# A change to a kernel

A Trainium2 kernel in raw Bass. Each change is traced through the code before it is run; then its result is given, and at the end why.

## The inputs

From the reference program:

~~~python
D_MODEL = 1024
BATCH = 1
SEQ = 512
DEPTH = 1
HEAD_DIM = 64
MOBA_HEADS = 8
MOBA_BLOCK = 256
MOBA_TOPK = 3
SWA_Q_HEADS = 8
SWA_KV_HEADS = 2
SWA_WINDOW = 128
N_REL_BUCKETS = 32
REL_MAX_DISTANCE = 2048
D_FF = 4 * D_MODEL
Q_CHUNK = 128
NORM_EPS = 1e-6
MOBA_WIDTH = MOBA_HEADS * HEAD_DIM
SWA_Q_WIDTH = SWA_Q_HEADS * HEAD_DIM
SWA_KV_WIDTH = SWA_KV_HEADS * HEAD_DIM
N_ATTN_HEADS = MOBA_HEADS + SWA_Q_HEADS
IN_WIDTH = 3 * MOBA_WIDTH + SWA_Q_WIDTH + 2 * SWA_KV_WIDTH + 2 * D_MODEL
kernel_name = "hybrid_moba_swa_gated_block"
_drawn_inputs = setup_inputs
def setup_inputs(seed: int = 0) -> dict:
    key = jax.random.key(seed)
    ks = jax.random.split(key, 20)
    f32 = jnp.float32
    nrm = lambda k, shape, s: jax.random.normal(k, shape, f32) * s
    return {
        "x": nrm(ks[0], (BATCH, SEQ, D_MODEL), 1.0),
        "rel_bias": nrm(ks[1], (N_REL_BUCKETS, N_ATTN_HEADS), 0.5),
        "g_mix": 1.0 + nrm(ks[2], (DEPTH, D_MODEL), 0.02),
        "w_in": nrm(ks[3], (DEPTH, D_MODEL, IN_WIDTH), D_MODEL ** -0.5),
        "b_gate": nrm(ks[4], (DEPTH, 2 * D_MODEL), 0.02),
        "q_norm_a": 1.0 + nrm(ks[5], (DEPTH, HEAD_DIM), 0.02),
        "k_norm_a": 1.0 + nrm(ks[6], (DEPTH, HEAD_DIM), 0.02),
        "q_norm_b": 1.0 + nrm(ks[7], (DEPTH, HEAD_DIM), 0.02),
        "k_norm_b": 1.0 + nrm(ks[8], (DEPTH, HEAD_DIM), 0.02),
        "sinks": nrm(ks[9], (DEPTH, SWA_Q_HEADS), 0.5),
        "w_branch_a": nrm(ks[10], (DEPTH, MOBA_WIDTH, D_MODEL), MOBA_WIDTH ** -0.5),
        "w_branch_b": nrm(ks[11], (DEPTH, SWA_Q_WIDTH, D_MODEL), SWA_Q_WIDTH ** -0.5),
        "w_out": nrm(ks[12], (DEPTH, D_MODEL, D_MODEL), D_MODEL ** -0.5),
        "g_ffn": 1.0 + nrm(ks[13], (DEPTH, D_MODEL), 0.02),
        "w_ff1": nrm(ks[14], (DEPTH, D_MODEL, D_FF), D_MODEL ** -0.5),
        "w_ff2": nrm(ks[15], (DEPTH, D_FF, D_MODEL), D_FF ** -0.5),
    }
def setup_inputs(seed=0):
    import zlib
    import numpy as np
    out = dict(_drawn_inputs(seed))
    spreads = {}
    factors = {'g_mix': 8.0,
     'b_gate': 8.0,
     'q_norm_a': 8.0,
     'k_norm_a': 8.0,
     'q_norm_b': 8.0,
     'k_norm_b': 8.0,
     'sinks': 29.841,
     'g_ffn': 8.669}
    for name, (base, spread) in spreads.items():
        noise = np.random.default_rng([zlib.crc32(name.encode()), seed]).standard_normal(out[name].shape)
        drawn = base * np.exp(spread * noise) if base else spread * noise
        out[name] = __import__('jax').numpy.asarray(drawn.astype(out[name].dtype))
    for name, factor in factors.items():
        out[name] = (out[name] * factor).astype(out[name].dtype)
    return out
~~~

## The kernel

This version passes the check below. Parts that the changes do not touch are left out, as marked.

~~~python
import numpy as np
import concourse.bass as bass
from concourse import mybir
from contextlib import ExitStack
D, S, HD, DFF = 1024, 512, 64, 4096
P = 128
KT = D // P
QT = S // P
NBUCKET, MAXDIST, WINDOW = 32, 2048, 128
EPS = 1e-6
MASK = -1e30
NH = 16
N_QKV, N_GATE, N_BRANCH, N_OUT = 18, 16, 8, 8
G_GATE = N_QKV
G_BRANCH = G_GATE + N_GATE
G_OUT = G_BRANCH + N_BRANCH
G_FF = G_OUT + N_OUT
CHUNKS, TILES = 8, 4
N_FF = CHUNKS * TILES
G_DOWN = G_FF + N_FF
N_SLABS = G_DOWN + N_FF
# ... lines 22 to 27 stand in the diff
QKV_KIND = ["va"] * N_VA + ["k", "q", "q", "q", "q"] + ["k", "q"] * 4 + ["v"]
QKV_TILE = [None] * N_VA + [0, 1, 2, 3, 4] + [5, 9, 6, 10, 7, 11, 8, 12] + [0]
FIRST_A = 9
Y_B, Y_A = 1, 9
C_MIX, C_FFN, C_BGATE, C_NORM, C_SINK, N_PAR = 0, 8, 16, 32, 36, 44
T_A, T_B, N_TAB = 0, 640, 1024
B11, B12, B21, B22 = range(4)
PRODUCTS = 7
X_BANK, Z_BANK, Y_BANK = 0, 2, 4
BANK_OF = [X_BANK, Z_BANK, Y_BANK, X_BANK, Z_BANK, Y_BANK, Z_BANK]
READ_LAST = [3, 6, 5, 0, 1, 2, 4]
OPENS = (0, 1, 2)
SUM_OF = [None, 1, 3, 0, 3, 1, 2]
SLOT = [0, 1, 2, 3, 0, 1, 2]
FREED_BY = [4, 5, 6, 3, 0, 1, 2]
# ... lines 43 to 47 left out
LAST_T_UNITS, LAST_B_UNITS = (1, 6), (0, 2, 3, 4, 5)
STEPS = 4 * NH // 2
def norm_column(slab):
    return C_NORM + (0 if slab < FIRST_A else 2) + (QKV_KIND[slab] == "q")
def build(nc, x_t, slabs, params, table, onehot, tab_dram, out):
    F32, R = mybir.dt.float32, mybir.dt.float32r
    ALU, ACT = mybir.AluOpType, mybir.ActivationFunctionType
    ctx = ExitStack()
    with ctx:
        def sb(name, shape, dt):
            return ctx.enter_context(nc.sbuf_tensor(name, shape, dt))
        def two(name, shape):
            at = nc.sbuf_base
            first = sb(name, shape, R)
            return first, nc.alloc_sbuf_tensor_at(name + "_again", shape, F32, offset=at)
# ... lines 63 to 69 stand in the diff
        qk_lo, qk_lo_again = two("qk_lo", [P, 13, S])
        v_parts = sb("v_parts", [P, 5, D], R)
        vb_parts = v_parts[:, 0, :].rearrange("p (r a d) -> p r a d", r=QT, a=4)
        va_parts = v_parts[:, 1:5, :].rearrange("p j n -> p (j n)").rearrange(
            "p (r t a d) -> p r t a d", r=QT, t=4, a=4)
        va_hi_part = [va_parts[:, r, :, :, :].rearrange("p t a d -> p (t a) d")[:, 0::2, :] for r in range(QT)]
        va_lo_part = [va_parts[:, r, :, :, :].rearrange("p t a d -> p (t a) d")[:, 1::2, :] for r in range(QT)]
        store = sb("store", [P, 16, S], F32)
        pt_hi = sb("pt_hi", [P, QT, S], R)
        pt_lo, pt_lo_again = two("pt_lo", [P, QT, S])
        y_both = sb("y_both", [P, S], F32)
        probs = sb("probs", [P, 4, S], F32)
        bias_m = sb("bias_m", [P, 4, S], F32)
        r_all = sb("r_all", [P, S], F32)
        ident = sb("ident", [P, P], F32)
        ones = sb("ones", [P, 1], F32)
        head_ones = pt_lo[:, 1, 0:P]
        par = sb("par", [P, N_PAR], F32)
        softmax = sb("softmax", [P, 3, 8], F32)
# ... lines 89 to 120 left out
        slab_2, slab_3 = (G_FF + 2) % WS, (G_FF + 3) % WS
        last_from = unit_from[:6] + [raw_b[B11]]
        last_hi = [unit_hi[0], w_hi[:, slab_2, :], w_hi[:, slab_3, :], unit_hi[3], unit_hi[1], unit_hi[2], unit_hi[0]]
        last_lo = [unit_lo[0], w_lo[:, slab_2, :], w_lo[:, slab_3, :], unit_lo[3], unit_lo[1], unit_lo[2], unit_lo[0]]
        def w_slot(k, c):
            return last_hi[k] if isinstance(c, int) and c == CHUNKS - 1 and k in (1, 2) else None
        def unit_at(k, c):
            if isinstance(c, int) and c == CHUNKS - 1:
# ... lines 129 to 135 left out
        a11, a12, a21, a22 = u_block(0, 0), u_block(1, 0), u_block(0, 1), u_block(1, 1)
        s_2, s_3 = halves(x_lo_again[:, 7, :]), halves(x_hi_again[:, 7, :])
        s_4 = halves(y_both[:, :])
        u_from = [a11, s_2, a21, a12, s_3, s_4, a22]
        sums = [[store[:, 8 + 2 * (m + 2 * (j // 2)) + j % 2, :] for m in range(2)] for j in range(4)]
        common = [pt_lo_again[:, 2 + m, :] for m in range(2)]
        x1_rows = store[:, 8:16, :].rearrange("p (t a) n -> p t (a n)", a=2)
        ms2, r2 = softmax[:, 0, 0:QT], softmax[:, 1, 0:QT]
        arrived = [sem(f"slab_arrived{i}") for i in range(RAW)]
        x_arrived = [sem(f"x_arrived{i}") for i in range(KT)]
        par_arrived = sem("par_arrived")
        tab_arrived = sem("tab_arrived")
        tab_stored = sem("tab_stored")
        bias_arrived = [sem(f"bias_arrived{i}") for i in range(4)]
        out_stored = sem("out_stored")
# ... lines 151 to 156 stand in the diff
        xsq_ready, xsum_ready = sem("xsq_ready"), sem("xsum_ready")
        va_hi_ready, va_lo_ready = sem("va_hi_ready"), sem("va_lo_ready")
        r_col_ready = sem("r_col_ready")
        xsum_hi_ready, xsum_lo_ready = sem("xsum_hi_ready"), sem("xsum_lo_ready")
        first_arrived = [sem("first_arrived0"), sem("first_arrived1")]
        first_ready = sem("first_ready")
        rest_ready = sem("rest_ready")
        ms_done, ms_ready, r_root_ready, r_ready = (sem(n) for n in ("ms_done", "ms_ready", "r_root_ready", "r_ready"))
        tab_done, tab_copied = sem("tab_done"), sem("tab_copied")
        hot_ready, tabw_hi_ready, tabw_lo_ready = sem("hot_ready"), sem("tabw_hi_ready"), sem("tabw_lo_ready")
        pre_ready, pre_v_ready = sem("pre_ready"), sem("pre_v_ready")
        sq_ready, ss_done, ss_read = sem("sq_ready"), sem("ss_done"), sem("ss_read")
        sq_lo_ready = sem("sq_lo_ready")
        root_ready, fix_ready = sem("root_ready"), sem("fix_ready")
        qk_hi_ready, qk_lo_ready = sem("qk_hi_ready"), sem("qk_lo_ready")
# ... lines 172 to 176 left out
        pv_done, y_part_ready, y_sum_ready = sem("pv_done"), sem("y_part_ready"), sem("y_sum_ready")
        y_hi_ready, y_lo_ready = sem("y_hi_ready"), sem("y_lo_ready")
        gate_ready = sem("gate_ready")
        part_ready, m_ready = sem("part_ready"), sem("m_ready")
        m_hi_ready, m_lo_ready = sem("m_hi_ready"), sem("m_lo_ready")
        x2_arrived = [sem(f"x2_arrived{i}") for i in range(KT)]
        x1_hi_ready, x1_lo_ready = sem("x1_hi_ready"), sem("x1_lo_ready")
        x1t_done, x1_rows_ready = sem("x1t_done"), sem("x1_rows_ready")
        ms2_ready, r2_ready = sem("ms2_ready"), sem("r2_ready")
        relu_ready, u_ready, s_ready = sem("relu_ready"), sem("u_ready"), sem("s_ready")
        u_hi_ready, u_lo_ready = sem("u_hi_ready"), sem("u_lo_ready")
        b_arrived = [sem(f"b_arrived{i}") for i in range(4)]
        t_ready, t_lo_ready, b_lo_ready = sem("t_ready"), sem("t_lo_ready"), sem("b_lo_ready")
        unit_hi_ready = sem("unit_hi_ready")
# ... lines 191 to 196 stand in the diff
            return sum(kind == "v" for kind in QKV_KIND[:slab])
        def read(g):
            return g - N_QKV + 1
        def acc(g):
            return bank[(0, 1, 2, 6, 7)[g % 5]]
        def is_v(g):
            return QKV_KIND[g] == "v"
        N_QK, N_V = qk_count(N_QKV), v_count(N_QKV)
        LAST_Q, LAST_V = N_QKV - 2, N_QKV - 1
        def ss_bank(n):
            return bank[3 + n % 2] if n < N_QK - 1 else acc(LAST_Q - 2)
        def va_tile(r):
            return acc(r)[:, :].rearrange("p (h d) -> p h d", h=2 * N_VA)
        def key_tiles(i, qt):
# ... lines 211 to 262 left out
        def unit_count(k, c):
            order = LAST_UNITS if isinstance(c, int) and c == CHUNKS - 1 else range(PRODUCTS)
# ... lines 265 to 269 left out
        def freed_count(k, c):
            by = (LAST_FREED_BY if isinstance(c, int) and c == CHUNKS - 1 else FREED_BY)[k]
# ... lines 272 to 274 left out
        def tokens(j, m):
            return m + 2 * (j // 2)
        HALVES = [slice(0, S // 2), slice(S // 2, S)]
        def factor(j, m):
            t = tokens(j, m)
            return r2[:, t:t + 1]
        def load_first(engine, g):
            engine.dma_start(w_raw[:, g, 0:FIRST * P], slabs[g][:, 0:FIRST * P]).then_inc(first_arrived[g], 16)
        def load_rest(engine, g):
            engine.dma_start(w_raw[:, g, FIRST * P:D], slabs[g][:, FIRST * P:D]).then_inc(arrived[g], 16)
        block = ctx.enter_context(nc.Block())
        @block.sync
        def _(sp):
            def load_slab(g):
                if g >= RAW:
# ... lines 290 to 295 stand in the diff
            def load_bias(i):
                if i >= 4:
                    sp.wait_ge(max_ready, 8 * (i // 2 - 1))
                else:
                    sp.wait_ge(tab_stored, 16)
                at, n = (T_B, 2 * P) if i < 8 else (T_A, S)
                src = bass.AP(tensor=tab_dram.tensor, offset=i * N_TAB + at, ap=[[1, P], [1, n]])
                sp.dma_start(bias_m[:, i % 4, 0:n], src).then_inc(bias_arrived[i % 4], 16)
            sp.dma_start(par[:, :], params).then_inc(par_arrived, 16)
            for k in range(KT):
                if k == 4:
                    load_first(sp, 1)
                    load_rest(sp, 1)
                sp.dma_start(store[:, k, :], x_t[k]).then_inc(x_arrived[k], 16)
            sp.dma_start(hot, onehot).then_inc(tab_arrived, 16)
            sp.dma_start(tabw[0:NBUCKET, :], table).then_inc(tab_arrived, 16)
            def load_down(b, src):
                sp.dma_start(raw_b[b], src).then_inc(b_arrived[b], 16)
            def slab_of(c, g):
                if isinstance(c, int):
                    return slabs[c * TILES + g]
                at = sp.snap(c * TILES + g)
                return slabs[bass.ds(at, 1)].rearrange("a p n -> (a p) n")
            for g in range(2, G_FF + AHEAD):
                if g == 16:
                    sp.wait_ge(tab_copied, 2)
                    sp.dma_start(tab_dram, tab).then_inc(tab_stored, 16)
                if g == 17:
                    for i in range(4):
                        load_bias(i)
                if g >= G_GATE + 7 and (g - G_GATE - 3) % 2 == 0 and g - G_GATE - 3 < NH:
                    load_bias(g - G_GATE - 3)
                    load_bias(g - G_GATE - 2)
                if G_BRANCH + 6 <= g < G_OUT + 6:
                    n = g - G_BRANCH - 6
                    sp.wait_ge(acc_read, read(G_BRANCH + n))
                    sp.dma_start(store[:, n, :], x_t[n]).then_inc(x2_arrived[n], 16)
                if G_OUT + 5 <= g < G_OUT + 9:
                    if g == G_OUT + 5:
                        sp.wait_ge(max_ready, 2 * STEPS)
                        sp.wait_ge(slab_done, G_OUT)
                    b = (B11, B12, B22, B21)[g - G_OUT - 5]
                    load_down(b, slabs[G_DOWN + b])
# ... lines 339 to 345 stand in the diff
                sp.wait_ge(done, count)
                load_down(b, src)
            def loads(c, ups):
                for j in ups:
                    load_up(j, c)
                reload(B11, product_done, product_count(2, 1, c), c)
                reload(B12, product_done, product_count(4, 1, c), c)
                reload(B22, b_lo_ready, c * 3 + 3, c)
                reload(B21, t_lo_ready, c * 4 + 4, c)
            with sp.Fori(0, CHUNKS - 2) as c:
                loads(c, range(AHEAD, AHEAD + TILES))
            loads(CHUNKS - 2, [AHEAD])
            def store_part(count, j, m, part):
                sp.wait_ge(out_ready, count)
                at = slice(S * (j % 2) + part.start, S * (j % 2) + part.stop)
                sp.dma_start(out[tokens(j, m)][:, at], sums[j][m][:, part]).then_inc(out_stored, 16)
# ... lines 362 to 365 left out
            sp.wait_ge(out_stored, 16 * 9)
        @block.gpsimd
        def _(pool):
# ... lines 369 to 373 left out
            pool.wait_ge(w_hi_ready, 1)
            pool.tensor_scalar(w_hi[:, 0, FIRST * P:D], w_raw[:, 0, FIRST * P:D], 1.0, 0.0,
                               ALU.mult, ALU.add).then_inc(w_hi_ready, 1)
            def split_lo(g, count):
                pool.wait_ge(w_hi_ready, count)
                pool.tensor_tensor(w_lo[:, g % WS, :], w_raw[:, g % RAW, :],
                                   w_hi[:, g % WS, :].bitcast(F32), ALU.subtract).then_inc(w_lo_ready, 1)
            def qk_split_lo(g):
                t, n = QKV_TILE[g], qk_count(g)
                pool.wait_ge(qk_hi_ready, n + 1)
                pool.tensor_tensor(qk_lo[:, t, :], pre[n % 2], qk_hi[:, t, :].bitcast(F32),
                                   ALU.subtract).then_inc(qk_lo_ready, 1)
# ... lines 386 to 391 left out
            def y_lo(p):
                pool.wait_ge(y_hi_ready, p + 1)
                pool.tensor_tensor(qk_lo[:, y_tile(p), :], y_both[:, :], qk_hi[:, y_tile(p), :].bitcast(F32),
                                   ALU.subtract).then_inc(y_lo_ready, 1)
            pool.wait_ge(w_lo_ready, 3)
            for s in range(4, G_GATE + 2):
                split_lo(s, s + 3)
                if s - 4 >= N_VA:
                    qk_split_lo(s - 4)
            for step in range(STEPS + 1):
                if step >= 1:
                    normalise(step - 1)
                if step == 4:
                    qk_split_lo(LAST_Q)
                if step >= 3 and step % 2:
                    s = G_GATE + 2 + (step - 3) // 2
                    split_lo(s, s + 3)
                if step >= 8 and step % 4 == 0:
# ... lines 410 to 419 stand in the diff
                pool.tensor_tensor(low, from_, high.bitcast(F32), ALU.subtract).then_inc(b_lo_ready, 1)
            def chunk_lows(c):
                down_lo(0, c)
                up_lo(3, c)
                up_lo(4, c)
                down_lo(3, c)
                up_lo(5, c)
                up_lo(6, c)
                down_lo(5, c)
            def last_lows(c):
                down_lo(0, c)
                up_lo(3, c)
                pool.wait_ge(s_ready, c * 4 + 4)
                down_lo(2, c)
                pool.wait_ge(u_lo_ready, u_count(2, c))
                down_lo(3, c)
# ... lines 436 to 442 stand in the diff
        def _(act):
            def split_hi(g, c=0):
                act.wait_ge(arrived[g % RAW], 16 * (g // RAW + 1) + c * (16 * TILES // RAW))
                if g >= WS:
                    act.wait_ge(slab_done, c * TILES + (g - WS + 1))
                act.activation(w_hi[:, g % WS, :], w_raw[:, g % RAW, :], ACT.Copy).then_inc(w_hi_ready, 1)
            def hi_part(g, part, loaded):
                act.wait_ge(loaded, 16)
                act.activation(w_hi[:, g, part], w_raw[:, g, part], ACT.Copy).then_inc(w_hi_ready, 1)
            load_first(act, 0)
            act.preload_act_table_set("natural_log_exp_and_others")
            load_rest(act, 0)
            act.wait_ge(par_arrived, 16)
            for k in range(KT):
                if k == 0:
                    hi_part(0, slice(0, FIRST * P), first_arrived[0])
                if k == 4:
                    act.wait_ge(w_hi_ready, 2)
                    hi_part(1, slice(0, FIRST * P), first_arrived[1])
                    hi_part(1, slice(FIRST * P, D), arrived[1])
                act.wait_ge(x_arrived[k], 16)
                act.activation(x_hi[:, k, :], store[:, k, :], ACT.Copy,
                               scale=par[:, C_MIX + k:C_MIX + k + 1]).then_inc(x_hi_ready, 1)
# ... lines 466 to 477 left out
            def power(out_, square, in_, ready, count):
                act.activation(out_, in_, ACT.Ln).then_inc(ready, 1)
                act.wait_ge(ready, count - 2)
                act.activation(out_, out_, ACT.Exp, scale=-0.5).then_inc(ready, 1)
                act.wait_ge(ready, count - 1)
                act.activation(square, out_, ACT.Square).then_inc(ready, 1)
            def qkv_hi(g):
# ... lines 485 to 488 left out
                act.activation(qk_hi[:, t, :], pre[n % 2], ACT.Copy).then_inc(qk_hi_ready, 1)
            def v_hi(g):
                act.wait_ge(vt_done, v_count(g) + 1)
                act.activation(vb_parts[:, :, 0::2, :],
                               bank[5][:, :].rearrange("p (t e d) -> p t e d", t=QT, e=2),
                               ACT.Copy).then_inc(v_hi_ready, 1)
# ... lines 495 to 500 left out
            def va_hi(r):
                act.wait_ge(slab_done, N_VA)
                act.wait_ge(r_col_ready, QT)
                act.activation(va_hi_part[r], va_tile(r), ACT.Copy,
                               scale=r_col[:, r:r + 1]).then_inc(va_hi_ready, 1)
# ... lines 506 to 512 left out
            def table_hi():
                act.wait_ge(tab_arrived, 32)
                act.wait_ge(const_ready, 3)
                act.activation(tabw_hi, tabw, ACT.Copy).then_inc(tabw_hi_ready, 1)
                for h in range(2):
                    act.activation(hot_r[h], hot[:, S * h:S * h + S], ACT.Copy).then_inc(hot_ready, 1)
# ... lines 519 to 528 left out
            def exps(step):
                for u, i, e, qt in units(step):
                    n = P * key_tiles(i, qt)[1]
                    if i < 8:
                        if u >= 4:
                            act.wait_ge(pt_done, u - 3)
                        act.activation(probs[:, u % 4, n:n + 1], par[:, C_SINK + i:C_SINK + i + 1],
                                       ACT.Copy).then_inc(sink_ready, 1)
# ... lines 537 to 539 left out
                    act.activation(probs[:, u % 4, 0:n], probs[:, u % 4, 0:n], ACT.Exp, scale=-1.0,
                                   bias=neg[:, u % 8:u % 8 + 1],
                                   accum_out=den[:, u % 8:u % 8 + 1]).then_inc(exp_ready, 1)
            def probs_t_hi(step):
                for u, i, e, qt in units(step):
                    keys = key_columns(i, qt)
                    act.wait_ge(pt_done, u + 1)
                    act.activation(pt_hi[:, slot(u), keys], bank[5 + e][:, keys], ACT.Copy).then_inc(pt_hi_ready, 1)
# ... lines 548 to 552 left out
            def y_parts(p):
                for i in (2 * p, 2 * p + 1):
# ... lines 555 to 557 left out
                    act.activation(y_part(i), y_bank(i % 2)[HD:P, :], ACT.Copy).then_inc(y_part_ready, 1)
            def y_hi(p):
                act.wait_ge(y_sum_ready, 2 * p + 2)
                act.activation(qk_hi[:, y_tile(p), :], y_both[:, :], ACT.Copy).then_inc(y_hi_ready, 1)
# ... lines 562 to 584 left out
            for n in range(N_BRANCH):
# ... lines 586 to 589 left out
                act.activation(x_hi[:, n, :], tmp_a, ACT.Copy).then_inc(m_hi_ready, 1)
            def x1_rows_copy(n):
                act.wait_ge(x1t_done, n + 1)
                act.activation(x1_rows[:, :, P * n:P * n + P], bank[n % 5][:, :].rearrange("p (t n) -> p t n", t=QT),
                               ACT.Copy).then_inc(x1_rows_ready, 1)
            for n in range(N_OUT):
                split_hi(G_OUT + n + 2)
                act.wait_ge(acc_read, read(G_OUT + n))
                act.activation(qk_hi[:, n, :], store[:, n, :], ACT.Copy,
                               scale=par[:, C_FFN + n:C_FFN + n + 1]).then_inc(x1_hi_ready, 1)
                if n:
                    x1_rows_copy(n - 1)
            def relu(j, c):
                act.wait_ge(slab_done, c * TILES + (G_FF + j + 1))
                act.activation(u_raw[:, j % TILES, :], bank[7 - j % 2][:, :], ACT.Relu).then_inc(relu_ready, 1)
            def square(j, c):
                act.wait_ge(relu_ready, c * TILES + (j + 1))
                u = u_raw[:, j % TILES, :]
                act.activation(u, u, ACT.Square).then_inc(u_ready, 1)
            def down_hi(k, c):
                from_, high, _ = unit_at(k, c)
                if k in T_UNITS:
                    act.wait_ge(t_ready, c * 4 + {1: 2, 2: 1, 4: 3, 6: 4}[k])
                else:
                    act.wait_ge(b_arrived[{0: B11, 3: B21, 5: B22}[k]], c * 16 + 16)
                if high is w_slot(k, c):
                    act.wait_ge(slab_done, c * TILES + (G_FF + k + 2))
                else:
                    act.wait_ge(product_done, freed_count(k, c))
                act.activation(high, from_, ACT.Copy).then_inc(unit_hi_ready, 1)
            def u_part_hi(k, c):
                if k in (1, 2, 4, 5):
                    act.wait_ge(s_ready, c * 4 + {4: 1, 2: 2, 1: 3, 5: 4}[k])
# ... lines 623 to 628 stand in the diff
            def chunk(c, first=False):
                down_hi(0, c)
                down_hi(1, c)
# ... lines 632 to 637 stand in the diff
                    mean_squares(0)
                    mean_squares(1)
# ... lines 640 to 645 stand in the diff
                if first:
                    mean_squares(2)
                    mean_squares(3)
                relu(3, c)
                square(3, c)
# ... lines 651 to 657 stand in the diff
                square(4, c)
                down_hi(5, c)
                down_hi(6, c)
            def last_chunk(c):
# ... lines 662 to 667 stand in the diff
                square(2, c)
                u_part_hi(0, c)
                down_hi(1, c)
                u_part_hi(4, c)
                relu(3, c)
                square(3, c)
                down_hi(2, c)
                for k in (1, 2, 3):
                    u_part_hi(k, c)
                down_hi(4, c)
                u_part_hi(5, c)
                down_hi(5, c)
                u_part_hi(6, c)
                down_hi(6, c)
            relu(0, 0)
            split_hi(G_FF + 2)
            square(0, 0)
            x1_rows_copy(KT - 1)
            chunk(0, first=True)
            with act.Fori(1, CHUNKS - 1) as c:
                chunk(c)
            last_chunk(CHUNKS - 1)
        @block.vector
        def _(dve):
            dve.memset(ones[:, :], 1.0 / D).then_inc(const_ready, 1)
# ... lines 693 to 696 left out
            dve.memset(mean_ones.bitcast(F32), 1.0 / D)
# ... lines 698 to 705 left out
            def split_first(g):
                part = slice(0, FIRST * P)
                dve.wait_ge(w_hi_ready, 2 * g + 1)
                dve.tensor_tensor(w_lo[:, g, part], w_raw[:, g, part], w_hi[:, g, part].bitcast(F32),
                                  ALU.subtract).then_inc(first_ready, 1)
            def split_rest(g):
                part = slice(FIRST * P, D)
                dve.wait_ge(w_hi_ready, 2 * g + 2)
                dve.tensor_tensor(w_lo[:, g, part], w_raw[:, g, part], w_hi[:, g, part].bitcast(F32),
                                  ALU.subtract).then_inc(rest_ready, 1)
            for k in range(KT):
# ... lines 717 to 724 left out
                dve.scalar_tensor_tensor(out=x_lo[:, k, :], in0=store[:, k, :],
                                         scalar=par[:, C_MIX + k:C_MIX + k + 1],
                                         in1=x_hi[:, k, :].bitcast(F32), op0=ALU.mult,
                                         op1=ALU.subtract).then_inc(x_lo_ready, 1)
            def split_lo(g, lots):
                dve.wait_ge(w_hi_ready, g + 3)
                dve.tensor_tensor(w_lo[:, g % WS, :], w_raw[:, g % RAW, :],
                                  w_hi[:, g % WS, :].bitcast(F32), ALU.subtract).then_inc(w_lo_ready, lots)
            split_lo(2, 2)
            for k in range(1, KT):
                if k == KT - 2:
                    split_lo(3, 1)
# ... lines 737 to 739 left out
                if k == KT - 1:
                    dve.tensor_tensor(x_sum_hi, x_sum, xsq[k % 4], ALU.add).then_inc(xsum_hi_ready, 1)
                dve.tensor_tensor(x_sum, x_sum, xsq[k % 4], ALU.add).then_inc(xsum_ready, 1)
            dve.wait_ge(xsum_hi_ready, 1)
            dve.wait_ge(xsum_ready, KT - 1)
            dve.tensor_tensor(x_sum_lo, x_sum, x_sum_hi.bitcast(F32), ALU.subtract).then_inc(xsum_lo_ready, 1)
            def refine(out_, root_, square, x, ready, count):
# ... lines 747 to 749 left out
                dve.scalar_tensor_tensor(out=out_, in0=out_, scalar=1.5, in1=root_, op0=ALU.add,
                                         op1=ALU.mult).then_inc(ready, 1)
            def qk_split_squares(g):
# ... lines 753 to 756 left out
                dve.tensor_tensor(sq_lo[n % 2], sq[n % 2], sq_hi[n % 2].bitcast(F32),
                                  ALU.subtract).then_inc(sq_lo_ready, 1)
            def x_mean_square():
                dve.wait_ge(ms_done, 1)
                dve.tensor_scalar(r_inv_sq, bank[5][:, :], EPS, None, ALU.add).then_inc(ms_ready, 1)
# ... lines 762 to 766 left out
                for r in range(QT):
                    if r:
                        dve.wait_ge(r_col_ready, r)
                    dve.tensor_tensor_reduce(out=diagonal, in0=r_all[:, P * r:P * r + P], in1=ident[:, :], scale=1.0,
                                             scalar=0.0, op0=ALU.mult, op1=ALU.add,
                                             accum_out=r_col[:, r:r + 1]).then_inc(r_col_ready, 1)
            def va_lo(r):
                dve.wait_ge(va_hi_ready, r + 1)
                dve.scalar_tensor_tensor(out=va_lo_part[r], in0=va_tile(r), scalar=r_col[:, r:r + 1],
                                         in1=va_hi_part[r].bitcast(F32), op0=ALU.mult,
                                         op1=ALU.subtract).then_inc(va_lo_ready, 1)
            def qk_mean(g):
# ... lines 779 to 782 left out
                dve.scalar_tensor_tensor(out=mean_sq[n % 2], in0=r_inv_sq, scalar=EPS, in1=ss_bank(n)[:, :],
                                         op0=ALU.mult, op1=ALU.add).then_inc(ss_read, 1)
# ... lines 785 to 805 left out
            def v_split_lo(g):
                t = QKV_TILE[g]
                dve.wait_ge(v_hi_ready, v_count(g) + 1)
                dve.tensor_tensor(vb_parts[:, :, 1::2, :],
                                  bank[5][:, :].rearrange("p (t e d) -> p t e d", t=QT, e=2),
                                  vb_parts[:, :, 0::2, :].bitcast(F32),
                                  ALU.subtract).then_inc(v_lo_ready, 1)
# ... lines 813 to 818 left out
            for g in range(N_VA, N_QKV):
                if g in (10, 11):
                    table_half(g - 10)
                if g == 8:
                    dve.wait_ge(tabw_hi_ready, 1)
                    dve.tensor_tensor(tabw_lo, tabw, tabw_hi.bitcast(F32), ALU.subtract).then_inc(tabw_lo_ready, 1)
# ... lines 825 to 832 left out
            def scores_max(u, i, e, qt):
# ... lines 834 to 840 left out
                dve.tensor_tensor_reduce(
                    out=probs[:, u % 4, 0:n], in0=scores_at(step, e), in1=bias_m[:, i % 4, bias_columns(i, n)],
                    scale=-1.0, scalar=par[:, C_SINK + i:C_SINK + i + 1] if i < 8 else 3e38,
                    op0=ALU.add, op1=ALU.min, accum_out=neg[:, u % 8:u % 8 + 1]).then_inc(max_ready, 1)
# ... lines 845 to 848 left out
            def probs_t_lo(u, i, e, qt):
                keys = key_columns(i, qt)
                dve.wait_ge(pt_hi_ready, u + 1)
                dve.tensor_tensor(pt_lo[:, slot(u), keys], bank[5 + e][:, keys], pt_hi[:, slot(u), keys].bitcast(F32),
                                  ALU.subtract).then_inc(pt_lo_ready, 1)
# ... lines 854 to 857 left out
            def y_sums(p):
                for i in (2 * p, 2 * p + 1):
# ... lines 860 to 862 left out
                    dve.tensor_tensor(y_both[HEADS[i % 2], ::-1], y_bank(i % 2)[0:HD, :], y_part(i),
                                      ALU.add).then_inc(y_sum_ready, 1)
            def y_lo(p):
                dve.wait_ge(y_hi_ready, p + 1)
                dve.tensor_tensor(qk_lo[:, y_tile(p), :], y_both[:, :], qk_hi[:, y_tile(p), :].bitcast(F32),
                                  ALU.subtract).then_inc(y_lo_ready, 1)
# ... lines 869 to 887 left out
            for n in range(N_BRANCH):
# ... lines 889 to 897 left out
                if g + 2 == LATE:
                    dve.wait_ge(w_hi_ready, LATE + 3)
                    dve.wait_ge(w_lo_ready, LATE - 1)
                    dve.tensor_tensor(w_lo[:, LATE % WS, :], w_raw[:, LATE % RAW, :],
                                      w_hi[:, LATE % WS, :].bitcast(F32), ALU.subtract).then_inc(w_lo_ready, 1)
                dve.wait_ge(part_ready, n + 1)
                dve.wait_ge(acc_read, read(g))
                dve.tensor_tensor(tmp_a, tmp_a, tmp_b, ALU.add).then_inc(m_ready, 1)
                dve.wait_ge(m_hi_ready, n + 1)
                dve.tensor_tensor(x_lo[:, n, :], tmp_a, x_hi[:, n, :].bitcast(F32),
                                  ALU.subtract).then_inc(m_lo_ready, 1)
            for n in range(N_OUT):
# ... lines 910 to 912 left out
                dve.tensor_tensor(store[:, n, :], bank[5 + n % 2][:, :], store[:, n, :],
                                  ALU.add).then_inc(acc_read, 1)
                dve.wait_ge(x1_hi_ready, n + 1)
                dve.scalar_tensor_tensor(out=qk_lo[:, n, :], in0=store[:, n, :],
                                         scalar=par[:, C_FFN + n:C_FFN + n + 1],
                                         in1=qk_hi[:, n, :].bitcast(F32), op0=ALU.mult,
                                         op1=ALU.subtract).then_inc(x1_lo_ready, 1)
            def weight_sum_1(c):
                dve.wait_ge(b_arrived[B11], c * 16 + 16)
                dve.wait_ge(b_arrived[B12], c * 16 + 16)
                dve.tensor_tensor(t_1, raw_b[B12], raw_b[B11], ALU.subtract).then_inc(t_ready, 1)
            def weight_sum_2(c):
                dve.wait_ge(b_arrived[B22], c * 16 + 16)
                dve.wait_ge(t_ready, c * 4 + 1)
                dve.tensor_tensor(t_2, raw_b[B22], t_1, ALU.subtract).then_inc(t_ready, 1)
            def weight_sum_3(c):
                dve.tensor_tensor(raw_b[B12], raw_b[B22], raw_b[B12], ALU.subtract).then_inc(t_ready, 1)
            def weight_sum_4(c):
                dve.wait_ge(b_arrived[B21], c * 16 + 16)
                dve.tensor_tensor(t_2, raw_b[B21], t_2, ALU.subtract).then_inc(t_ready, 1)
# ... lines 933 to 939 left out
            def down_lo(k, c):
                from_, high, low = unit_at(k, c)
                dve.wait_ge(unit_hi_ready, unit_count(k, c))
                dve.tensor_tensor(low, from_, high.bitcast(F32), ALU.subtract).then_inc(t_lo_ready, 1)
            def u_part_lo(k, c):
                dve.wait_ge(u_hi_ready, u_count(k, c))
                dve.tensor_tensor(halves(x_lo[:, k, :]), u_from[k], halves(x_hi[:, k, :]).bitcast(F32),
                                  ALU.subtract).then_inc(u_lo_ready, 1)
            def u_sums_even(c):
                dve.wait_ge(u_ready, c * TILES + 3)
                dve.tensor_tensor(s_3, a11, a21, ALU.subtract).then_inc(s_ready, 1)
                u_part_lo(0, c)
                u_part_lo(4, c)
            def u_sums_odd(c):
                dve.wait_ge(u_ready, c * TILES + 4)
                dve.tensor_tensor(a21, a21, a22, ALU.add).then_inc(s_ready, 1)
                dve.wait_ge(s_ready, c * 4 + 2)
                dve.tensor_tensor(s_2, a21, a11, ALU.subtract).then_inc(s_ready, 1)
                dve.wait_ge(s_ready, c * 4 + 3)
                dve.tensor_tensor(s_4, a12, s_2, ALU.subtract).then_inc(s_ready, 1)
# ... lines 960 to 963 left out
            def scaled(j, m, product, ready):
                to = sums[j][m]
                dve.scalar_tensor_tensor(out=to, in0=product, scalar=factor(j, m), in1=to,
                                         op0=ALU.mult, op1=ALU.add).then_inc(ready, 1)
            def add_product(k, m, c):
# ... lines 969 to 972 left out
                if k == 0:
                    dve.tensor_tensor(common[m], out_, common[m], ALU.add).then_inc(sum_read, 1)
# ... lines 975 to 989 left out
            dve.tensor_scalar(r2, ms2, 1.0 / D, EPS, ALU.mult, ALU.add).then_inc(r2_ready, 1)
# ... lines 991 to 994 left out
            with dve.Fori(1, CHUNKS - 2) as c:
# ... lines 996 to 999 left out
            b, c = CHUNKS - 2, CHUNKS - 1
# ... lines 1001 to 1016 left out
            dve.tensor_tensor(last_from[6], raw_b[B21], t_2, ALU.subtract).then_inc(t_ready, 1)
# ... lines 1018 to 1048 left out
            dve.scalar_tensor_tensor(out=to[:, part], in0=bank[Z_BANK + 1][:, part], scalar=factor(2, 1),
                                     in1=to[:, part], op0=ALU.mult, op1=ALU.add).then_inc(rest_sum_ready, 1)
# ... lines 1051 to 1055 left out
            for h, part in enumerate(HALVES):
# ... lines 1057 to 1061 left out
                dve.scalar_tensor_tensor(out=to[:, part], in0=product[:, part], scalar=factor(2, 1), in1=to[:, part],
                                         op0=ALU.mult, op1=ALU.add).then_inc(out_ready, 1)
        @block.tensor
        def _(pe):
# ... lines 1066 to 1073 left out
            def weight(g, kt):
                c = slice(P * kt, P * kt + P)
                return w_hi[:, g % WS, c], w_lo[:, g % WS, c]
# ... lines 1077 to 1103 left out
            def qkv_read(g):
                if g < N_VA:
                    pe.wait_ge(va_lo_ready, g + 1)
                elif is_v(g):
# ... lines 1108 to 1132 left out
            def va_weight(kt):
                g, at = kt // 2, slice(S * (kt % 2), S * (kt % 2) + S)
                return w_hi[:, g % WS, at], w_lo[:, g % WS, at]
            def va_product(kt, r, n):
# ... lines 1137 to 1139 left out
                elif n == 1:
                    if kt % 2 == 0 and kt < 4:
                        pe.wait_ge(first_ready, kt // 2 + 1)
                    elif kt < 4:
# ... lines 1144 to 1149 left out
            for kt in range(KT):
                if kt < 4:
                    pe.wait_ge(w_hi_ready, kt + 1)
                else:
                    pe.wait_ge(w_lo_ready, kt // 2)
# ... lines 1155 to 1166 left out
            for g in range(N_VA, N_QKV):
                pe.wait_ge(w_lo_ready, g)
# ... lines 1169 to 1226 left out
            def gate_part(j, kts, stop):
                g = G_GATE + j
                if kts[0] == 0:
                    pe.wait_ge(w_lo_ready, g)
# ... lines 1231 to 1258 left out
            def branch_b(n, kts=(0, 1, 2, 3)):
                g = G_BRANCH + n
                if kts[0] == 0:
                    pe.wait_ge(w_lo_ready, g)
                    if n == 0:
                        pe.wait_ge(acc_read, read(g - 1))
                    elif n == 1:
# ... lines 1266 to 1290 left out
            def out_part(n, kts):
                g = G_OUT + n
                if kts[0] == 0:
                    pe.wait_ge(w_lo_ready, g)
# ... lines 1295 to 1303 left out
                pe.wait_ge(acc_read, read(G_OUT + n))
                if n >= 5:
                    pe.wait_ge(x1_rows_ready, n - 4)
                for t in range(QT):
                    last = pe.transpose(bank[n % 5][:, P * t:P * t + P], store[:, n, P * t:P * t + P], ident[:, :])
                    if (n, t) == (N_OUT - 2, 0):
                        last.then_inc(product_done, 2 * PRODUCTS)
                last.then_inc(x1t_done, 1)
            out_part(0, range(KT - 1))
            out_part(1, [0, 1])
            out_part(0, [KT - 1])
            out_part(1, range(2, KT))
            x1_transpose(0)
            for n in range(2, N_OUT):
                out_part(n, range(KT))
# ... lines 1319 to 1325 stand in the diff
            def product_part(k, m, out_, high, low, cols, opens):
                to = out_[:, cols]
                for p in range(2):
                    at = slice(S // 2 * p + P * m, S // 2 * p + P * m + P)
                    u_high, u_low = x_hi[:, k, at], x_lo[:, k, at]
                    pe.matmul(to, u_high, high[:, p, cols], start=(opens and p == 0), stop=False,
                              skip_group_check=True)
                    pe.matmul(to, u_high, low[:, p, cols], start=False, stop=False, skip_group_check=True)
                    last = pe.matmul(to, u_low, high[:, p, cols], start=False, stop=(p == 1), skip_group_check=True)
                return last
            def product(k, c, final=False):
                by_dve, by_pool = (LAST_T_UNITS, LAST_B_UNITS) if final else (T_UNITS, B_UNITS)
                if k in by_dve:
                    pe.wait_ge(t_lo_ready, c * len(T_UNITS) + (by_dve.index(k) + 1))
                else:
# ... lines 1341 to 1345 left out
                for m in range(2):
                    back = READ_LAST[k]
                    if final and k == 6:
                        pe.wait_ge(out_ready, 3 + m)
                    else:
                        pe.wait_ge(sum_read, product_count(back, m, c) - (2 * PRODUCTS if back >= k else 0))
                    out_ = bank[BANK_OF[k] + m]
                    if final and (k, m) == (6, 1):
                        product_part(k, m, out_, high, low, HALVES[0], False).then_inc(half_done, 1)
                        product_part(k, m, bank[LAST_HALF], high, low, HALVES[1], True).then_inc(product_done, 1)
                    else:
                        product_part(k, m, out_, high, low, slice(0, S), k in OPENS).then_inc(product_done, 1)
            pe.wait_ge(w_lo_ready, G_FF)
            for kt in range(KT):
                pe.wait_ge(x1_lo_ready, kt + 1)
                last = slab_part(G_FF, bank[7], from_qk, [kt], kt == 0, kt == KT - 1)
            last.then_inc(slab_done, 1)
            x1_transpose(N_OUT - 1)
            with pe.Fori(0, CHUNKS - 2) as c:
                for j in range(1, TILES + 1):
                    up(j, c)
                for k in range(PRODUCTS):
                    product(k, c)
            b, c = CHUNKS - 2, CHUNKS - 1
            for j in range(1, TILES + 1):
                up(j, b)
            for k in range(5):
                product(k, b)
            for j in range(1, TILES):
                up(j, c)
            for k in (5, 6):
                product(k, b)
            for k in range(PRODUCTS):
                product(k, c, True)
def rel_bucket(n):
    n = np.maximum(n, 0)
    exact = NBUCKET // 2
    nf = np.maximum(n, 1).astype(np.float32)
    large = exact + (np.log(nf / np.float32(exact)) / np.float32(np.log(MAXDIST / exact))
                     * np.float32(NBUCKET - exact)).astype(np.int32)
    return np.where(n < exact, n, np.minimum(large, NBUCKET - 1))
# ... lines 1387 to 1393 left out
def as_slabs(w):
    n = w.shape[1] // P
    return w.reshape(KT, P, n, P).transpose(2, 1, 0, 3).reshape(n, P, D)
def kernel(**inputs):
# ... lines 1398 to 1403 left out
    at = np.cumsum([0, wa, wa, wa, wa, 2 * HD, 2 * HD, D])
    qa, ka, va, qb, kb, vb, ga, gb = (w_in[:, i:j] for i, j in zip(at, [*at[1:], w_in.shape[1]]))
    qb = qb.reshape(D, 8, HD)[:, order_b].reshape(D, wa)
    ka, qa = ka.reshape(D, 4, P), qa.reshape(D, 4, P)
    kq = [t[:, p] for p in range(4) for t in (ka, qa)]
    va_slabs = va.reshape(KT // 2, 2, P, S).transpose(0, 2, 1, 3).reshape(KT // 2, P, D)
    w_qkv = np.concatenate([kb, qb, *kq, vb, ga, gb], axis=1)
    branch_b = a["w_branch_b"][0].reshape(8, HD, D)[order_b].reshape(wa, D)
    w_branch = np.concatenate([branch_b, a["w_branch_a"][0]], axis=0)
    half = D // 2
    down = a["w_ff2"][0].reshape(CHUNKS, 2, 2, P, 2, half).transpose(0, 2, 4, 3, 1, 5).reshape(N_FF, P, D)
# ... lines 1415 to 1425 left out
    arrays = {
        "x_t": a["x"].reshape(S, D).T.reshape(KT, P, S),
# ... lines 1428 to 1434 left out
    out = nc.dram_tensor("out", (QT, P, D), F32, kind="ExternalOutput").ap()
    build(nc, *aps, tab_dram, out)
    r = run_bass_kernel_spmd(nc, [arrays], core_ids=[0])
    return r.results[0]["out"].reshape(1, S, D)
~~~

## The check

Each version is built for the chip and then run in the instruction-level simulator with its race detector on. The run must end, and the outputs must be finite and agree with the reference within bounds. A version can fail by a data race, a semaphore race, a deadlock, NaN or inf, wrong values, a read of memory that it has not written, or a refusal by the build. The simulator fills memory that was never written with NaN and refuses most reads of bytes that still belong to an earlier tile.

## Change 1, to the kernel above

~~~diff
--- before.py
+++ after.py
@@ -22,6 +22,7 @@
 LATE = G_BRANCH + 2
 AHEAD = 7
 RAW, WS = 4, 2
+CHUNK_SLOTS = TILES // WS
 FIRST = 4
 WARM_UP = 10
 N_VA = 4
@@ -63,7 +64,8 @@
         def sem(name):
             return ctx.enter_context(nc.semaphore(name))
         w_raw = sb("w_raw", [P, RAW, D], F32)
-        w_hi, w_lo = sb("w_hi", [P, WS, D], R), sb("w_lo", [P, WS, D], R)
+        w_hi = sb("w_hi", [P, WS, D], R)
+        w_lo, w_lo_again = two("w_lo", [P, WS, D])
         x_hi, x_hi_again = two("x_hi", [P, KT, S])
         x_lo, x_lo_again = two("x_lo", [P, KT, S])
         qk_hi, qk_hi_again = two("qk_hi", [P, 13, S])
@@ -151,6 +153,8 @@
         const_ready, ident_ready = sem("const_ready"), sem("ident_ready")
         par_ready = sem("par_ready")
         w_hi_ready, w_lo_ready = sem("w_hi_ready"), sem("w_lo_ready")
+        w_minus_ready = sem("w_minus_ready")
+        w_lo_added = [sem(f"w_lo_added{i}") for i in range(WS)]
         slab_done = sem("slab_done")
         acc_read = sem("acc_read")
         x_hi_ready, x_lo_ready = sem("x_hi_ready"), sem("x_lo_ready")
@@ -191,6 +195,8 @@
         product_done, sum_read = sem("product_done"), sem("sum_read")
         rest_sum_ready, half_done = sem("rest_sum_ready"), sem("half_done")
         out_ready = sem("out_ready")
+        def lo_added(j, c):
+            return 16 * (CHUNK_SLOTS * c + (j - 1) // WS + 1)
         def qk_count(slab):
             return sum(kind in "qk" for kind in QKV_KIND[:slab])
         def v_count(slab):
@@ -290,6 +296,8 @@
                     if g < RAW + 2:
                         sp.wait_ge(first_ready, g - RAW + 1)
                         sp.wait_ge(rest_ready, g - RAW + 1)
+                    elif g - RAW > G_FF:
+                        sp.wait_ge(w_lo_added[(g - RAW) % WS], lo_added(g - RAW - G_FF, 0))
                     else:
                         sp.wait_ge(w_lo_ready, g - RAW)
                 sp.dma_start(w_raw[:, g % RAW, :], slabs[g]).then_inc(arrived[g % RAW], 16)
@@ -339,7 +347,7 @@
                 load_slab(g)
             def load_up(j, c):
                 src = slab_of(c, G_FF + j)
-                sp.wait_ge(w_lo_ready, c * TILES + (G_FF + j - RAW))
+                sp.wait_ge(w_lo_added[(G_FF + j - RAW) % WS], lo_added(j - RAW, c))
                 sp.dma_start(w_raw[:, (G_FF + j) % RAW, :], src).then_inc(arrived[(G_FF + j) % RAW], 16)
             def reload(b, done, count, c):
                 src = slab_of(c, G_DOWN + TILES + b)
@@ -410,10 +418,17 @@
                     y_lo(step // 4 - 2)
             split_lo(G_BRANCH + 1, G_BRANCH + 4)
             split_lo(LATE + 1, LATE + 4)
-            for g in range(LATE + 2, G_FF + 3):
+            for g in range(LATE + 2, G_FF + 1):
                 split_lo(g, g + 3)
+            for g in (G_FF + 1, G_FF + 2):
+                pool.wait_ge(w_hi_ready, g + 3)
+                pool.tensor_tensor(w_lo[:, g % WS, :], w_raw[:, g % RAW, :],
+                                   w_hi[:, g % WS, :].bitcast(F32), ALU.subtract).then_inc(w_lo_added[g % WS], 16)
             def up_lo(j, c):
-                split_lo(G_FF + j, c * TILES + (G_FF + j + 3))
+                g = G_FF + j
+                pool.wait_ge(w_minus_ready, c * TILES + (j - 2))
+                pool.dma_start(w_lo_again[:, g % WS, :], w_raw[:, g % RAW, :],
+                               accum_op=ALU.add).then_inc(w_lo_added[g % WS], 16)
             def down_lo(k, c):
                 from_, high, low = unit_at(k, c)
                 pool.wait_ge(unit_hi_ready, unit_count(k, c))
@@ -436,7 +451,7 @@
                 down_lo(4, c)
                 pool.wait_ge(u_lo_ready, u_count(3, c))
                 down_lo(5, c)
-            with pool.Fori(0, CHUNKS - 1) as c:
+            for c in range(CHUNKS - 1):
                 chunk_lows(c)
             last_lows(CHUNKS - 1)
         @block.scalar
@@ -623,6 +638,10 @@
                 else:
                     act.wait_ge(u_ready, c * TILES + (3 if k == 0 else 4))
                 act.activation(halves(x_hi[:, k, :]), u_from[k], ACT.Copy).then_inc(u_hi_ready, 1)
+            def split_minus(j, c):
+                g = G_FF + j
+                act.activation(w_lo[:, g % WS, :], w_raw[:, g % RAW, :], ACT.Copy,
+                               scale=-1.0).then_inc(w_minus_ready, 1)
             def mean_squares(t):
                 act.activation(flat(store[:, 2 * t:2 * t + 2, :]), x1_rows[:, t, :], ACT.Square,
                                accum_out=ms2[:, t:t + 1]).then_inc(ms2_ready, 1)
@@ -632,6 +651,7 @@
                 down_hi(2, c)
                 relu(1, c)
                 split_hi(G_FF + 3, c)
+                split_minus(3, c)
                 square(1, c)
                 if first:
                     act.wait_ge(x1_rows_ready, KT)
@@ -640,6 +660,7 @@
                 down_hi(3, c)
                 relu(2, c)
                 split_hi(G_FF + 4, c)
+                split_minus(4, c)
                 square(2, c)
                 u_part_hi(0, c)
                 u_part_hi(4, c)
@@ -651,7 +672,9 @@
                 for k in U_ORDER[2:]:
                     u_part_hi(k, c)
                 split_hi(G_FF + 5, c)
+                split_minus(5, c)
                 split_hi(G_FF + 6, c)
+                split_minus(6, c)
                 down_hi(4, c)
                 act.wait_ge(u_lo_ready, c * PRODUCTS + PRODUCTS)
                 relu(4, c)
@@ -662,6 +685,7 @@
                 down_hi(0, c)
                 relu(1, c)
                 split_hi(G_FF + 3, c)
+                split_minus(3, c)
                 square(1, c)
                 down_hi(3, c)
                 relu(2, c)
@@ -1319,7 +1343,7 @@
                 x1_transpose(n - 1)
             def up(j, c):
                 g = G_FF + j
-                pe.wait_ge(w_lo_ready, c * TILES + g)
+                pe.wait_ge(w_lo_added[g % WS], lo_added(j, c))
                 if j >= 2:
                     pe.wait_ge(relu_ready, c * TILES + (j - 1))
                 slab_part(g, bank[7 - j % 2], from_qk, range(KT)).then_inc(slab_done, 1)
~~~

### Trace

1. The diff, in order.
- `CHUNK_SLOTS = TILES // WS` = 2.
- `w_lo` comes from `two`: an R tensor plus the F32 alias `w_lo_again` on the same bytes.
- New semaphores: `w_minus_ready` and `w_lo_added[0..1]`.
- `lo_added(j, c)` = 16 * (2c + (j-1)//2 + 1).
- `load_slab` waits on `w_lo_added` when g - RAW > G_FF.
- `load_up` waits on `w_lo_added` instead of `w_lo_ready`.
- Pool: slabs 51 and 52 add 16 to `w_lo_added`. `up_lo` becomes an accumulating DMA from `w_raw` into `w_lo_again`.
- Pool `Fori(0, 7)` becomes a Python loop.
- ACT: `split_minus` follows `split_hi` for j = 3..6 in `chunk`, and for j = 3 in `last_chunk`.
- PE `up` waits on `w_lo_added[g % WS]`.

2. Constants. G_GATE = 18, G_BRANCH = 34, G_OUT = 42 and G_FF = 50. With WS = 2, slab 51 uses slot 1, 52 slot 0, 53 slot 1 and 54 slot 0. `lo_added` gives 16, 16, 32, 32, 48, 48 for j = 1..6 at c = 0. At c = 1, j = 1 it gives 48, which equals j = 5 at c = 0, the same slab 55. The two numberings agree.

3. Is `w_lo_ready` still right where it remains? The DVE `split_lo(2, 2)` brings it to 2 and slab 3 to 3, so slab g leaves it at g. The Pool loop `range(LATE + 2, G_FF + 1)` ends with slab 50, value 50. The largest remaining waits are `pe.wait_ge(w_lo_ready, G_FF)` = 50 and `load_slab(54)`, which takes the else branch with 50. Slabs 55 and 56 take the new branch: slot 1 >= 16 and slot 0 >= 16, met by the two Pool `tensor_tensor` instructions. None of these waits is out of reach.

4. Increments of `w_lo_added`. Slot 1 gets 16 from slab 51, then 16 from the DMA for each of 53, 55, and so on. Up to chunk 6 there are 1 + 2*7 = 15 increments, value 240. In `last_lows`, `up_lo(3, 7)` makes it 256. The PE's last wait is `lo_added(3, 7)` = 16 * (14+1+1) = 256. Slot 0 ends at 16 * 15 = 240, and `lo_added(2, 7)` = 240. `arrived` already goes past 300, so 256 is no new range.

5. `w_minus_ready`: chunk c adds four, in the order 3, 4, 5, 6. Pool waits 4c + (j - 2), which is 1..4 at c = 0 and 13..16 at c = 3. At c = 7 it waits 29, and ACT has 28 + 1. The order in `chunk_lows` (3, 4, 5, 6) is the same.

6. Can two accumulating DMAs be in flight on one semaphore, so that partial increments fill a wait? DMA 55 needs `split_minus(5)`, which stands after `split_hi(55)`. That waits for `slab_done` >= 54, so slab 53 is done. Slab 53 ran only after `w_lo_added[1]` reached 32, the full completion of DMA 53. The same chain puts the Pool increment of slab 51 before DMA 53. Each slot's semaphore sees one increment source at a time, so a wait for a full multiple of 16 means landed data.

7. The semaphore is shared by a Pool compute increment and DMAs. The Trainium skill's DMA page advises a dedicated semaphore that is 0 at first DMA use. Here `w_lo_added[1]` holds 16 at the first DMA. Does the arithmetic break? Increments add and each wait counts the earlier 16, so the values are right. Whether a tool refuses the mixture is not shown; this stays as a risk.

8. The bytes of `w_lo`. `split_minus(3, 0)` writes slot 1. The previous readers are the matmuls of slab 51. `split_hi(53)`, just ahead on ACT, waits `slab_done` >= 52, so they are finished. ACT is strict FIFO, so its next instruction follows that wait. The DMA then reads and writes slot 1 after `w_minus_ready`, and PE reads only after the full count. Accumulating DMAs leave their destination unprotected in between, but no one else touches this slot during that time.

9. `w_hi` for PE: formerly Pool's wait on `w_hi_ready` was passed on to PE. Now it comes through `split_minus`, a later ACT instruction writing another buffer. Could `split_hi` still be writing? ACT runs its queue in strict FIFO and the increment is attached to the completion of the later activation. So the earlier one is finished.

10. `w_raw`: `load_up(7, c)` overwrites slot 57 % 4 = 1, which held slab 53, and waits slot 1 >= 32 at c = 0. That is the completion of the DMA that reads it, which itself follows both ACT reads. For j = 10, j - RAW = 6, slot 0, value 48. The last one, `loads(6, [7])`, waits `lo_added(3, 6)` = 16 * 14 = 224 on slot 1, for slab 77. The slot rotation is closed. Arrival of the new slab is covered by `act.wait_ge(arrived...)` in `split_hi`.

11. Values. `split_minus` writes -w_raw rounded to R, which is -w_hi when rounding is symmetric. The DMA adds w_raw in F32: w_raw - w_hi, the same residual as before. The bytes are not rounded to R afterwards. The residual has few significant bits, and it is small beside w_hi, so any loss at the PE is far below the bounds. The earlier `dve.memset(mean_ones.bitcast(F32), ...)` also puts bytes into place through an F32 view, though its value is exact.

12. Legality: accumulation belongs to SWDGE, and this one is issued by `pool`. Source and destination are both F32, so there is no cast. Both are [128, 1024] with partitions in dim 0 and contiguous 4 KiB rows, and the destination names no element twice. ACT reads and writes SBUF with a constant scale. The alias starts at the old allocation's base and adds no space.

13. Deadlock: Pool in chunk c waits for `split_minus(3)`, placed directly behind the `split_hi` it used to wait for. ACT's minus instructions add no wait. The DMA leaves Pool free for `down_lo`. Unrolling Pool gives c = 0..6 as integers, none equal to 7, so `unit_at` keeps the normal branch. No cycle appears.

14. Last chunk: units 1 and 2 reuse the slots of slabs 52 and 53. `down_hi(1)` waits `slab_done` >= 4c + 53 and `down_hi(2)` waits 4c + 54, so the up matmuls, and before them the DMA into `w_lo` slot 1, are over. `down_lo` follows `unit_hi_ready`. No overlap remains.

15. Weighing: no printed line leaves an access unordered or a count wrong. The riskiest new access is the accumulating DMA into `w_lo_again`. It is closed by `pool.wait_ge(w_minus_ready, ...)` before it and `pe.wait_ge(w_lo_added[g % WS], lo_added(j, c))` after it. What remains is possible refusal of the mixed semaphore or of unrounded R bytes. The forecast is a pass.

Verdict before the run: it passes the check (chance of passing: 73 in 100).

### Result

The version read memory that it had not written, or went out of bounds.

~~~text
RuntimeError: Attempt to read data for sbuf tensor w_lo_again_49 (id: 9) accessed memory that's potentially conflicting with
  - w_lo (line 59, 
~~~

## Trying a fix

The message refuses a read through `w_lo_again_49` (id 9) because its bytes may conflict with `w_lo`; line 59 there is the `return` in `sb` that allocates `w_lo`, and the rest is cut. `two` made separate tensors over the same bytes. `split_minus(3, 0)` writes slot 1 through `w_lo`. The accumulating DMA of `up_lo` then reads its destination through `w_lo_again`, which has not written those bytes, so the semaphores cannot help. The change's `two("w_lo", ...)` set this off. The matmuls read `w_lo`, so the opposite handover would come if `split_minus` wrote `w_lo_again`. A repair can keep one tensor for all accesses and still show the DMA float32. A `bitcast(F32)` of `w_lo` supplies both; changing only `split_minus` would leave the PE's read refused.

~~~diff
--- before.py
+++ after.py
@@ -65,6 +65,5 @@
             return ctx.enter_context(nc.semaphore(name))
         w_raw = sb("w_raw", [P, RAW, D], F32)
-        w_hi = sb("w_hi", [P, WS, D], R)
-        w_lo, w_lo_again = two("w_lo", [P, WS, D])
+        w_hi, w_lo = sb("w_hi", [P, WS, D], R), sb("w_lo", [P, WS, D], R)
         x_hi, x_hi_again = two("x_hi", [P, KT, S])
         x_lo, x_lo_again = two("x_lo", [P, KT, S])
@@ -428,5 +427,5 @@
                 g = G_FF + j
                 pool.wait_ge(w_minus_ready, c * TILES + (j - 2))
-                pool.dma_start(w_lo_again[:, g % WS, :], w_raw[:, g % RAW, :],
+                pool.dma_start(w_lo[:, g % WS, :].bitcast(F32), w_raw[:, g % RAW, :],
                                accum_op=ALU.add).then_inc(w_lo_added[g % WS], 16)
             def down_lo(k, c):
~~~

ACT, the DMA and the PE now name the same tensor, so neither handover changes owner. Source and destination stay float32, the bytes and space are unchanged, and every semaphore count stands. The new risk is that the build now sees a float32 DMA feeding float32r matmul operands under one name and asks for rounding. A mixed-semaphore or ordering refusal could also have been hidden by the early stop. A pass is likelier. Chance of passing: 71 in 100.

The patched version stopped with an error in the simulator.

~~~text
RuntimeError: Attempt to update semaphore #127 w_lo_added1 in software dma but it must start at 0 and instead its value is 16
~~~

### A second try, on top of the first

The first try's alias refusal no longer shows; what that fault hid is the risk trace step 7 left open. The message says `w_lo_added1` (#127) must start at 0 for a software DMA but holds 16. That 16 comes from Pool's compute subtraction for slab 51, the first pass of `for g in (G_FF + 1, G_FF + 2)`; slab 53's DMA is first to use the semaphore. Slab 52 does the same to `w_lo_added[0]`. A repair can leave both semaphores to the DMAs. Counting slabs 51 and 52 in `w_lo_ready` again, to 51 and 52, does so without new semaphores. `lo_added` then loses one 16, `load_slab` waits for `w_lo_ready` throughout, and `up` must wait for both kinds, since its `lo_added` is 0 at `c` = 0 for `j` = 1 and 2.

~~~diff
--- before.py
+++ after.py
@@ -196,5 +196,5 @@
         out_ready = sem("out_ready")
         def lo_added(j, c):
-            return 16 * (CHUNK_SLOTS * c + (j - 1) // WS + 1)
+            return 16 * (CHUNK_SLOTS * c + (j - 1) // WS)
         def qk_count(slab):
             return sum(kind in "qk" for kind in QKV_KIND[:slab])
@@ -296,6 +296,4 @@
                         sp.wait_ge(first_ready, g - RAW + 1)
                         sp.wait_ge(rest_ready, g - RAW + 1)
-                    elif g - RAW > G_FF:
-                        sp.wait_ge(w_lo_added[(g - RAW) % WS], lo_added(g - RAW - G_FF, 0))
                     else:
                         sp.wait_ge(w_lo_ready, g - RAW)
@@ -418,10 +416,6 @@
             split_lo(G_BRANCH + 1, G_BRANCH + 4)
             split_lo(LATE + 1, LATE + 4)
-            for g in range(LATE + 2, G_FF + 1):
+            for g in range(LATE + 2, G_FF + 3):
                 split_lo(g, g + 3)
-            for g in (G_FF + 1, G_FF + 2):
-                pool.wait_ge(w_hi_ready, g + 3)
-                pool.tensor_tensor(w_lo[:, g % WS, :], w_raw[:, g % RAW, :],
-                                   w_hi[:, g % WS, :].bitcast(F32), ALU.subtract).then_inc(w_lo_added[g % WS], 16)
             def up_lo(j, c):
                 g = G_FF + j
@@ -1343,4 +1337,5 @@
             def up(j, c):
                 g = G_FF + j
+                pe.wait_ge(w_lo_ready, G_FF + min(j, WS))
                 pe.wait_ge(w_lo_added[g % WS], lo_added(j, c))
                 if j >= 2:
~~~

Both DMA semaphores now start at 0. Slab 53 brings slot 1 to 16, slab 55 to 32 and slab 81 to 240, matching `lo_added(3, 0)`, `lo_added(1, 1)` and `lo_added(3, 7)`. `load_up(7, 0)` waits for 16 on slot 1. `w_lo_ready` ends at 52, the largest value awaited. The risks left are the zero wait at `c` = 0, a rule against reusing a software DMA's semaphore above 0, and an ordering or rounding refusal still hidden. A pass is likelier. Chance of passing: 73 in 100.

The patched version passed the check.

The run confirms that both `w_lo_added` semaphores are 0 at their first DMA and that the zero wait at `c` = 0 and later DMAs above 0 are accepted; it was not run on a chip. The patch cures the semaphore fault; the earlier `bitcast` only renames the same bytes. Only `up` gains a wait, on `w_lo_ready`, which every `j` repeats. "`load_slab` waits for `w_lo_ready` throughout" is false: for `RAW <= g < RAW + 2` it waits for `first_ready` and `rest_ready`.

## Why change 1 failed

Two rules decide the case. The first is the check's ownership rule: bytes are read under the tensor that wrote them, and an accumulating DMA, by the Trainium skill's DMA page, reads its destination. Only the checker objects to the name: in the code both names are one address, and `pool.wait_ge(w_minus_ready, ...)` orders the read after the write. The original kernel kept `w_lo` under one name throughout.

The second is on the same page and, as the message shows, holds for a software DMA: its semaphore must be 0 at its first DMA use. This concerns the semaphore's starting value, so counting the earlier 16 in every wait does not satisfy it. Before the change the two kinds were apart: `w_lo_ready` took only compute increments, and no printed Pool line issued a DMA.

The trace in hindsight. Step 12 stopped short. It closed the operand with "The alias starts at the old allocation's base and adds no space", which settles space and address but not whose name the bytes carry. Step 8 even stated "The DMA then reads and writes slot 1", so the destination read was seen, yet its last writer, `act.activation(w_lo[:, g % WS, :], ...)`, was never compared by name.

The printed code showed the difference. `s_2`, an `x_lo_again` view, is written by DVE and read by DVE under that same name, while step 11's own `mean_ones.bitcast(F32)` shows a dtype view without a second tensor.

Step 7 found the second fault and weighed it too lightly. It quoted the rule, computed that `w_lo_added[1]` holds 16 at the first DMA, found that the sums still came out, and left a refusal as a mere risk. The run after the first try refused exactly that start, so this was reason enough to forecast a failure.

Step 9 took the completion of the later ACT instruction as completion of the earlier one; the pages state a strict FIFO queue for ACT but not completion order in so many words. No run contradicts that step, so it is thinly supported rather than shown false. The increments and waits in steps 2 to 5 and 10 recount correctly for the failing version; the patched version lowers every `lo_added` by 16.

To carry over. When an accumulating DMA targets an aliased tensor, count its destination as a read and check that the last writer used the same tensor name. For any software DMA, check that its semaphore is 0 at its first DMA use, since waits that allow for an earlier 16 do not make a nonzero start legal.
